# A change to a kernel

A Trainium2 kernel in raw Bass. Each change is traced through the code before it is run; then its result is given, and at the end why.

## The inputs

From the reference program:

~~~python
D_MODEL = 1024
BATCH = 1
SEQ = 256
DEPTH = 1
HEAD_DIM = 64
N_HEADS_FOX = 8
N_HEADS_MOBA = 8
FOX_WIDTH = N_HEADS_FOX * HEAD_DIM
MOBA_WIDTH = N_HEADS_MOBA * HEAD_DIM
MIX_WIDTH = FOX_WIDTH + MOBA_WIDTH
IN_WIDTH = 3 * FOX_WIDTH + 3 * MOBA_WIDTH + N_HEADS_FOX
Q_BLOCK = 128
MOBA_BLOCK = 256
MOBA_TOPK = 3
MOBA_Q_CHUNK = 64
NUM_BUCKETS = 32
MAX_DISTANCE = 128
N_EXPERTS = 32
TOP_K = 4
D_EXPERT = D_MODEL
SWIGLU_LIMIT = 7.0
SWIGLU_ALPHA = 1.702
EXPERT_ROW_BLOCK = 128
RMS_EPS = 1e-6
D_FF = 2816
F_GROUPS = 4
F_GROUP_CH = 128
F_WIDTH = F_GROUPS * F_GROUP_CH
DA_HEADS = 4
DA_HEAD_DIM = 64
DA_V_DIM = 2 * DA_HEAD_DIM
QK_WIDTH = DA_HEADS * 2 * DA_HEAD_DIM
V_WIDTH = DA_HEADS * DA_V_DIM
GATE_WIDTH = 2 * D_MODEL
IN_WIDTH_2 = F_WIDTH + 2 * QK_WIDTH + V_WIDTH + GATE_WIDTH
REL_BUCKETS = 32
REL_MAX_DIST = 128
NORM_EPS = 1e-6
SUBLN_EPS = 1e-5
_drawn_inputs = setup_inputs
def setup_inputs(seed=0):
    out = dict(first_inputs(seed))
    for name, value in second_inputs(seed + 1).items():
        if name != "x":
            out[name + "_2"] = value
    return out
def setup_inputs(seed=0):
    import zlib
    import numpy as np
    out = dict(_drawn_inputs(seed))
    spreads = {}
    factors = {'g_post_ffn': 3.39,
     'b_router': 2.841,
     'b_gate_up': 8.0,
     'b_down': 8.0,
     'ffn1_norm_2': 6.884,
     'mix_norm_2': 4.402,
     'lambda_q2_2': 37.52,
     'lambda_k2_2': 200.0,
     'subln_g_2': 179.325,
     'ffn2_norm_2': 29.562,
     'final_norm_2': 22.516,
     'rel_bias_2': 7.101,
     'lambda_k1_2': 4.118}
    for name, (base, spread) in spreads.items():
        noise = np.random.default_rng([zlib.crc32(name.encode()), seed]).standard_normal(out[name].shape)
        drawn = base * np.exp(spread * noise) if base else spread * noise
        out[name] = jnp.asarray(drawn.astype(out[name].dtype))
    for name, factor in factors.items():
        out[name] = (out[name] * factor).astype(out[name].dtype)
    return out
~~~

## The kernel

This version passes the check below. Parts that the changes do not touch are left out, as marked.

~~~python
import math
from contextlib import ExitStack
import concourse.bass as bass
import numpy as np
from concourse import mybir
F32 = mybir.dt.float32
F32R = mybir.dt.float32r
I32 = mybir.dt.int32
U32 = mybir.dt.uint32
ALU = mybir.AluOpType
ACT = mybir.ActivationFunctionType
AX = mybir.AxisListType.X
# ... lines 13 to 15 left out
D = 1024
KT = D // P
HALF = 512
# ... lines 19 to 66 left out
def two_blocks(nc, a, const1, const2, out):
    with ExitStack() as ctx:
# ... lines 69 to 75 left out
        def sem(name):
            if name not in sems:
                sems[name] = ctx.enter_context(nc.semaphore(name))
            return sems[name]
        PS = ctx.enter_context(nc.psum_tensor("PS", [P, 8, HALF], F32))
        ring = sb("ring", SLOTS * SLAB)
# ... lines 82 to 135 left out
        CUM_PARTS = [part(f"cum_{n}", arena_at, o, T)[:, :] for n, o in (("high", 12992), ("low", 12288))]
# ... lines 137 to 152 left out
        BGU_PARTS = [part(f"bgu_{n}", arena_at, 7680 + HALF * j, HALF)[:, :] for j, n in enumerate(("high", "low"))]
# ... lines 154 to 195 left out
        BIAS_PARTS = [part(f"bias_{n}", arena_at, o, 4 * TT * T)[:, :].rearrange("p (h t k) -> p h t k", h=4, t=TT)
                      for n, o in (("high", 14464), ("low", 0))]
# ... lines 198 to 206 left out
        YTH, YTL = (part(f"fourier_{n}", arena_at, o, 4 * T)[:, :].rearrange("p (h t) -> p h t", h=4)
                    for n, o in (("high", 0), ("low", 1024)))
# ... lines 209 to 269 left out
        pieces = []
        def piece(slab, kind, k0, n0):
            pieces.append((slab, kind, k0, n0))
            return len(pieces) - 1
        def piece_views(p):
            slab, kind, k0, n0 = pieces[p]
            nk, n = (KT, P) if kind == "T" else (2, HALF)
            o = D * (p % 4)
            high, low = (w[:, o:o + D].rearrange("p (k n) -> p k n", k=nk)
                         for w in ((WHf1, WLf1) if slab < MOE0 else (WHf, WLf)))
            return slab_view(slab)[:, k0:k0 + nk, n0:n0 + n], high, low
        def unit(kind, slab, n0, eng, op, dst, tt=0, gate_tile=None, gate=0, guard=0):
            made[eng] += 1
            u = dict(i=len(units), kind=kind, slab=slab, n0=n0, eng=eng, op=op, dst=dst, tt=tt, gate_tile=gate_tile,
                     gate=gate, guard=guard, ordinal=made[eng], pieces=[])
            if kind == "T":
                u["pieces"] = [piece(slab, kind, 0, n0)]
            elif tt == 0:
                u["pieces"] = [piece(slab, kind, k, n0) for k in range(0, KT, 2)]
            else:
                u["pieces"] = units[-1]["pieces"]
            u["ready"] = (sem("piece_mm"), u["pieces"][-1] + 1)
# ... lines 292 to 301 left out
        def q_units(slab, n0, dst, op):
            for j in range(4):
                unit("T", slab, n0 + j * P, "AD"[j % 2], op, dst[:, j, :])
        def v_units(slab, n0, dst):
            for tt in range(TT):
                unit("tok", slab, n0, "AD"[tt], "copy", dst[:, tt, :], tt=tt)
# ... lines 308 to 314 left out
        m1 = mark()
        FORGET, FORGET_SUM = m0[0] + 6, m0[0] + 14
        PIECES0 = len(pieces)
        wo1_pieces = [piece(WOUT, "tok", k, h * HALF) for k in range(0, KT, 2) for h in range(2)]
        wo1_done = len(pieces)
        down_pieces = []
        def ffn_units(base):
            used = [0] * KT
            for j in range(3):
                n = min(KT, FT - j * KT)
                gates = [unit("T", base + 2 * j, t * P, "D", "silu", GS[:, t, :], guard=used[t]) for t in range(n)]
                for t in range(n):
                    unit("T", base + 2 * j + 1, t * P, "D", "mul", FT * len(down_pieces) + j * KT + t,
                         gate_tile=GS[:, t, :], gate=gates[t])
                    used[t] = FT * len(down_pieces) + j * KT + t + 1
            down_pieces.append([[piece(base + 6 + j, "tok", k, h * HALF) for k in range(0, min(KT, FT - j * KT), 2)
                                 for h in range(2)] for j in range(3)])
        ffn_units(FF1)
        m2 = mark()
        v_units(WIN2, 0, U2)
        mu = mark()
        q_units(WIN2, HALF, QT2, "scale")
        q_units(WIN2 + 1, 0, KT2, "copy")
        v_units(WIN2 + 1, HALF, V2)
        mv = mark()
        PIECESV = len(pieces)
        for j in range(2):
            for t in range(KT):
                unit("T", WIN2 + 2 + j, t * P, "D", "sigmoid", SGB[:, t, j, :])
        m3 = mark()
        curves_done = made["curve"]
        HALF_GATES = mv[0] + KT
        branch_pieces = [piece(WFA, "T", 0, j * P) for j in range(KT)]
        wo_pieces = [piece(WOUT2, "tok", k, h * HALF) for k in range(0, KT, 2) for h in range(2)]
        PIECES1 = wo_done = len(pieces)
# ... lines 350 to 360 stand in the diff
        part_full = [slot_full[h // 2] if h % 2 == 0 and h < 2 * SLOTS else sem(f"part{h}_full") for h in range(PARTS)]
        def x_version(k, tt, h=1):
            return TT * (k - 1) + tt + 1 if k < 3 else 2 * TT * (k - 2) + 2 * tt + h + 1
        def xn_half(k, tt, h):
            return 2 * (TT * k + tt) + h + 1
        def sums_done(n, tt, h):
            return 1 + 3 * n + 2 * tt + h + 1
        def done(e, c=INL - 1):
            return INL * e + c + 2
        def before(e):
            return INL * e + 1
        def spare(e, c):
            return INL * (NE + 1) + 2 + (NCH - INL) * e + c - INL
        def spare_sel(e, c):
            return NE + 3 + (NCH - INL) * e + c - INL
        def to_spare(eng, counted):
            for s in counted:
                eng.wait_ge(sem(s), done(NE - 1))
                eng.sem_inc(sem(s), INL)
        def slab_wait(eng, g):
            eng.wait_ge(slot_full[slot_of[g]], full_count[g])
        def part_wait(eng, u):
            h, n = part_use(u)
            eng.wait_ge(part_full[h], n)
        def chunks(eng, count, e, body, counted):
            body(done(e, 0), 0)
            later_chunks(eng, count, e, body, counted)
        def later_chunks(eng, count, e, body, counted):
            def level(c):
                if c == INL:
                    return
                with eng.If(count > CH * c):
                    body(done(e, c), c)
                    level(c + 1)
                with eng.Else():
# ... lines 396 to 404 left out
        def last_piece(u):
            return next(n for n in (PIECES0, wo1_done, PIECESV, PIECES1, len(pieces)) if u["pieces"][-1] < n) - 1
# ... lines 407 to 418 left out
        def down_view(place):
            return part_at(place).rearrange("p (k n) -> p k n", k=KT // 2)
        block = ctx.enter_context(nc.Block())
        @block.sync
        def _(sp):
            def expert_part(j, e, place):
                if j < 4:
                    w = a["w_gate_up"][0, e].rearrange("(p k) n -> p k n", p=P)
                    return part_at(place).rearrange("p (k n) -> p k n", k=KT // 4), w[:, 2 * j:2 * j + 2, :]
                w = a["w_down"][0, e].rearrange("(p k) n -> p k n", p=P)
                return down_view(place), w[:, 4 * (j - 4):4 * (j - 3), :]
            def load_part(u):
                place = part_use(u)[0]
                if u >= PARTS:
                    v = u - PARTS
                    sp.wait_ge(part_mm[v % 6], done(v // 6))
                elif place in (0, 1):
                    sp.wait_ge(*release[ADA[-1]])
                elif place in (2, 3):
                    sp.wait_ge(*release[WOUT])
                elif place in (4, 5):
                    sp.wait_ge(*release[ADA[-2]])
                elif place in (6, 7):
                    sp.wait_ge(sem("piece_mm"), wo1_done)
                else:
                    sp.wait_ge(sem("biased"), 1)
                sp.dma_start(*expert_part(u % 6, u // 6, place)).then_inc(part_full[place], 16)
            def load(g):
                prev = slab_before[g]
                if g == WOUT2:
                    sp.wait_ge(sem("piece_mm"), down_done[0])
                elif g >= FF1 and (prev is None or prev < MOE0):
                    for place in (2 * slot_of[g], 2 * slot_of[g] + 1):
                        v = last_part(place)
# ... lines 453 to 458 stand in the diff
                    sp.dma_start(dst[:, :, 0:HALF], src[:, :, 0:HALF]).then_inc(sem("win_half"), 16)
                    dst, src = dst[:, :, HALF:D], src[:, :, HALF:D]
                if g == WFA:
                    sp.dma_start(dst, rows(a["w_fourier_out_2"][0], 0, 4, 0, D)).then_inc(slot_full[slot_of[g]], 16)
                    dst = slab_view(g)[:, 4:8, :]
                sp.dma_start(dst, src).then_inc(slot_full[slot_of[g]], 16)
            def small(dst, src, s):
                sp.dma_start(dst, src).then_inc(sem(s), 16)
            with nc.allow_non_contiguous_dma(reason="a few small vectors"):
                for g in ADA[0:1]:
                    load(g)
                small(X, a["x"][0].rearrange("(t p) d -> p t d", p=P), "x_in")
                for g in range(1, MOE0):
                    load(g)
                for u in range(2):
                    load_part(u)
                sp.wait_ge(sem("att_mm"), NHEAD // 2)
                small(WR, a["w_router"][0].rearrange("(k p) n -> p k n", p=P), "router_in")
                small(BRR, bass.AP(tensor=a["b_router"].tensor, offset=a["b_router"].offset, ap=[[0, P], [1, NE]]), "router_in")
                for t in range(QUARTERS):
                    small(BGU_RAW[CH * t:CH * (t + 1)].rearrange("p (u n) -> p u n", u=2),
                          a["b_gate_up"][0].rearrange("e (u n) -> e u n", u=2)[:, :, t * QC:(t + 1) * QC], "bgu_in")
                for t in range(QUARTERS):
                    small(BDN[CH * t:CH * (t + 1)], a["b_down"][0], "bdn_in")
            for u in range(2, 6 * NE):
                load_part(u)
            for g in stream[stream.index(FF1):]:
                if g == FF1:
                    with crowded(sp):
                        for j in range(6):
                            sp.wait_ge(part_mm[j], done(NE - 1))
                        with sp.Fori(0, NE) as e:
                            sp.wait_ge(sem("combined"), spare(e, INL) - 1)
                            for j in range(6):
# ... lines 493 to 495 left out
                                sp.dma_start(view, rows_).then_inc(sem("spare_in"), 16)
                        sp.wait_ge(sem("combined"), spare(NE - 1, NCH - 1))
                if g == WOUT2:
                    sp.wait_ge(sem("piece_mm"), down_done[0])
                    sp.dma_start(CS, const2[:, 0:4 * T].rearrange("p (t n) -> p t n", t=TT)).then_inc(sem("four_in"), 16)
                    sp.dma_start(CC, const2[:, 4 * T:5 * T].rearrange("p (a b) -> p a b", a=2)).then_inc(sem("four_in"), 16)
                    for j, n in enumerate(("lambda_q1_2", "lambda_k1_2", "lambda_q2_2", "lambda_k2_2")):
                        sp.dma_start(LAMR[:, j, :], a[n]).then_inc(sem("lam_in"), 16)
                load(g)
            for tt in range(TT):
                for h in range(2):
                    cols = slice(h * HALF, (h + 1) * HALF)
                    sp.wait_ge(sem("result_ready"), 2 * tt + h + 1)
                    sp.dma_start(out[0, tt * P:(tt + 1) * P, cols], XN[:, tt, cols]).then_inc(sem("stored"), 16)
            sp.wait_ge(sem("stored"), 16 * 2 * TT)
        @block.gpsimd
        def _(pool):
# ... lines 513 to 529 left out
                 "vals_in")
            def gate_rows(n, part, g):
                for t in range(QUARTERS):
                    for j, (w, o) in enumerate(((a["b_ada"], part * D), (a[g], 0))):
                        load(GB[n][CH * t:CH * (t + 1), j, :],
                             bass.AP(tensor=w.tensor, offset=w.offset + o + t * QC, ap=[[0, CH], [1, QC]]), "gb_in")
            def gate_spread(n, dst):
                pool.wait_ge(sem("ada_row"), 3 if n == 0 else 6)
                for t in range(QUARTERS):
                    pool.dma_start(gate_dram[n:n + 1, t * QC:(t + 1) * QC], GB[n][CH * t:CH * t + 1, 0, :]).then_inc(sem("gg_out"), 16)
                pool.wait_ge(sem("gg_out"), 16 * QUARTERS * (n + 1))
                load(dst, bass.AP(tensor=gate_dram.tensor, offset=gate_dram.offset + n * D, ap=[[0, P], [1, D]]), f"gg_in_{n}")
            gate_rows(0, 2, "g_post_mix")
            pool.wait_ge(sem("trow_out"), 16)
            for half in CUM_PARTS:
                pool.memset(half.bitcast(F32), 0.0).then_inc(sem("cum_zero"), 1)
            pool.wait_ge(sem("ada_rows_mm"), 3)
            load(TOEP, bass.AP(tensor=toeplitz_dram.tensor, offset=toeplitz_dram.offset,
                               ap=[[1, P], [384, 8], [1, T]]), "toep_in")
            pool.wait_ge(sem("piece_mm"), PIECES0)
            gate_spread(0, GGM)
            step = [0]
            def link(ins):
                step[0] += 1
                ins.then_inc(sem("pool_step"), 1)
                pool.wait_ge(sem("pool_step"), step[0])
            gate_rows(1, 5, "g_post_ffn")
            pool.wait_ge(sem("att_turned"), NHEAD // 2)
            pool.wait_ge(sem("buckets"), 1)
            link(pool.tensor_copy(BK, BKX))
            pool.sem_inc(sem("pool_kept"), 1)
            link(pool.memset(BIAS2, 0.0))
            pool.sem_inc(sem("pool_kept"), 1)
            gate_spread(1, GGF)
            pool.wait_ge(sem("piece_mm"), wo1_done)
# ... lines 565 to 570 stand in the diff
        @block.scalar
        def _(act):
            def load(dst, src, s):
                act.dma_start(dst, src).then_inc(sem(s), 16)
            for r, n in ((R_C, "c"), (R_GPM, "g_pre_mix"), (R_GPF, "g_pre_ffn"), (R_F1, "ffn1_norm_2"), (R_MN, "mix_norm_2"),
                         (R_F2, "ffn2_norm_2"), (R_ADA, "b_ada"), (R_SUB, "subln_g_2")):
                rows_of = a[n].rearrange("o (k p) -> (o k) p", p=P)
                load(VROWS[r:r + rows_of.shape[0]], rows_of, "vec_in")
            load(K1[:, :], const1[:, C_ID:C_ID + P], "k_in")
            load(OH, const1[0:NE, C_OH:C_OH + T], "oh_in")
            load(RB1, a["rel_bias"], "oh_in")
            load(IOTA[:, :], const1[:, C_IOTA:C_IOTA + P], "tri_in")
            load(TRI, const1[:, C_TRI:C_TRI + 2 * T].rearrange("p (t n) -> p t n", t=TT), "tri_in")
            def f(out_, in_, func=ACT.Copy, **kw):
                return nc.scalar.activation(out_, in_, func, **kw)
            root_loads = [0]
            def load_root():
                o = 90 + root_loads[0]
                f(ST[0:1, o:o + 1], ones[0:1, 0:1], ACT.Sqrt)
                root_loads[0] += 1
            split = [0]
            def split_until(p):
                while split[0] <= p:
                    q = split[0]
                    if q == 0:
                        act.wait_ge(sem("win_half"), 16)
                    elif q == 4 or pieces[q][0] != pieces[q - 1][0]:
                        slab_wait(act, pieces[q][0])
                    if q >= 4:
                        act.wait_ge(sem("piece_mm"), q - 3)
                    w, high, _ = piece_views(q)
                    f(high, w).then_inc(sem("split_high"), 1)
                    split[0] += 1
            def finish(u):
                act.wait_ge(sem("unit_D"), u["ordinal"])
# ... lines 606 to 609 left out
            def copy_units(u0, u1):
                waiting = None
                for u in units[u0:u1]:
                    split_until(min(u["pieces"][-1] + 3, last_piece(u)))
                    if u["op"] in SUMMED:
# ... lines 615 to 619 left out
                        continue
# ... lines 621 to 623 left out
                    if u["eng"] != "A":
                        continue
# ... lines 626 to 634 left out
            def norm(k, scale, bias):
                for tt in range(TT):
                    if k > 2 and tt and scale is not None:
                        split_until(split[0])
# ... lines 639 to 660 left out
            def norm_columns(k, scale, bias):
                if k >= 2:
                    split_until(split[0])
# ... lines 664 to 700 left out
            def post_norms_and_norm(scale, bias):
# ... lines 702 to 709 left out
                split_until(split[0])
# ... lines 711 to 814 left out
            for g in range(4):
                if g:
                    split_until(PIECESV + g - 1)
# ... lines 818 to 847 left out
            copy_units(mv[0], HALF_GATES)
            act.wait_ge(sem("sub_turned"), 2)
            f(OTH[:, 2:4, :], PS[:, 7, :].rearrange("p (h t) -> p h t", h=2), scale=ST[:, 73:74]).then_inc(sem("sub_sb"), 1)
            copy_units(HALF_GATES, m3[0])
            for j in range(KT):
                split_until(branch_pieces[j] + 4)
                act.wait_ge(sem("merged"), j + 1)
                f(MH[:, j, :], MSUM[j % 2]).then_inc(sem("merged_high"), 1)
            split_until(wo_done - 1)
            load_root()
            norm(4, VC[:, R_F2:R_F2 + 8], None)
            copy_units(m3[0], m4[0])
            split_until(len(pieces) - 1)
            load_root()
            norm(5, None, None)
        @block.tensor
        def _(pe):
            mm = nc.tensor.matmul
            def three(out_, lhs, rhs, first, last, **kw):
                mm(out_, lhs[0], rhs[0], start=first, stop=False, **kw)
                mm(out_, lhs[0], rhs[1], start=False, stop=False, **kw)
                return mm(out_, lhs[1], rhs[0], start=False, stop=last, **kw)
            def pair(bank, high, low, k, first, last):
                mm(PS[:, bank, :].rearrange("p (a t) -> p a t", a=2), high, HT_PAIR[:, :, k, :], start=first, stop=False,
                   skip_group_check=True)
                return mm(PS[:, bank, 0:T], low, HT_PAIR[:, 0, k, :], start=False, stop=last, skip_group_check=True)
            def keep_on(n, bank):
                for _ in range(n):
                    mm(PS[:, bank, HALF - P:HALF], ident, ident, start=True, stop=True, skip_group_check=True)
            def tok_rows(p, tt, parts, kt0, bank, first, last):
                _, high, low = piece_views(p)
                t0 = slice(tt * P, (tt + 1) * P)
                for k in range(2):
                    ins = three(PS[:, bank, :], [x[:, kt0 + k, t0] for x in parts], (high[:, k, :], low[:, k, :]),
# ... lines 882 to 888 stand in the diff
            def sum_rows(todo, parts, last_kt, ready=None):
                for p, kt0, h in todo[:-4]:
                    if ready is not None:
                        pe.wait_ge(sem(ready), kt0 + 2)
                    tok_piece(p, parts, kt0, lambda tt: 4 + 2 * tt + h, kt0 == 0, kt0 == last_kt)
                done_behind = {0: 1, 1: 2, 3: 1}
                for tt in range(TT):
# ... lines 896 to 902 stand in the diff
                        if tt == 1 and n in done_behind:
                            ins.then_inc(sem("piece_mm"), done_behind[n])
                        elif n >= 2:
                            ins.then_inc(sem("first_rows_mm"), 1)
            def unit_products(u0, u1, x, fresh=None):
                for u in units[u0:u1]:
                    new = fresh is not None and u["i"] - u0 < (1 if u["kind"] == "T" else 2)
                    if u["i"] >= 4:
                        prev = units[u["i"] - 4]
# ... lines 912 to 918 stand in the diff
                                pe.wait_ge(sem("ht_low"), KT * (fresh - 2) + max(k + 1, 2))
                            if u["op"] in SUMMED:
                                ins = pair(u["i"] % 4, high[:, k, :], low[:, k, :], k, k == 0, k == KT - 1)
                            else:
                                ins = three(PS[:, u["i"] % 4, 0:T], (high[:, k, :], low[:, k, :]), [part[:, k, :] for part in x],
                                            k == 0, k == KT - 1)
                        ins.then_inc(sem("piece_mm"), 1)
                    elif u["tt"] == 1:
                        for n, p in enumerate(u["pieces"]):
                            if new:
                                pe.wait_ge(sem("ht_low"), KT * (fresh - 2) + max(2 * n + 2, 4))
                            tok_piece(p, x, 2 * n, lambda tt: (u["i"] - 1 + tt) % 4, n == 0, n == 3)
            def turn_norm(k):
                for tt in range(TT):
                    keep_on(KEEP_ROWS[k][tt], 2)
                    for kt in range(KT):
                        if kt % (KT // 2) == 0:
                            pe.wait_ge(sem("xn"), xn_half(k, tt, kt // (KT // 2)))
                        o = (kt % 2) * T + tt * P
                        ins = nc.tensor.transpose(PS[:, kt // 2, o:o + P], XN[:, tt, kt * P:(kt + 1) * P], ident)
                        if tt == 1 and kt % 2:
                            ins.then_inc(sem("norm_turned"), 1)
            def norm(k):
                turn_norm(k)
                if k >= 2:
                    keep_on(KEEP_COLUMNS[k], 4)
                    return
                pe.wait_ge(sem("ht_A"), 4 * (k + 1))
                pe.wait_ge(sem("ht_D"), 4 * (k + 1))
            def ada_rows(part):
                slab_wait(pe, ADA[part])
                if part:
                    pe.wait_ge(sem("ada_row"), part)
                bank = ADA_BANK[part]
# ... lines 953 to 1037 left out
                for seg, (kt, to, first, last) in enumerate(((0, slice(0, P), True, True), (0, slice(P, T), True, False),
                                                             (1, slice(P, T), False, True))):
                    for n in range(2):
                        ins = mm(PS[DH * n:DH * (n + 1), MIX_BANK[p], to], V[kind][:, kt, col + DH * n:col + DH * (n + 1)],
                                 PRT[:, n, seg * P:(seg + 1) * P], start=first, stop=last)
                ins.then_inc(sem("att_mixed"), 1)
            def turn_pair(p):
                pe.wait_ge(sem("att_norm"), p + 1)
                if p == 0:
                    pe.wait_ge(sem("unit_A"), m1[1])
                    pe.wait_ge(sem("unit_D"), m1[2])
                if p:
                    pe.wait_ge(sem("att_turned_sb"), p)
                for n in range(2):
                    for c in range(3):
                        ins = nc.tensor.transpose(PS[:, 2 + n, c * P:(c + 1) * P], PR[p % 2][:, n, c * P:(c + 1) * P], ident)
                ins.then_inc(sem("att_turned"), 1)
            pairs = NHEAD // 2
            parts_at = {3: 3, 5: 4, 8: 5}
            for p in range(pairs + 1):
                if p < pairs:
                    scores(p)
                if p in parts_at:
                    (ada_sums if parts_at[p] in ADA_SUM else ada_rows)(parts_at[p])
                if p >= 2:
                    mix(p - 2)
                if p >= 1:
                    turn_pair(p - 1)
            todo = [(p, n // 2 * 2, n % 2) for n, p in enumerate(wo1_pieces)]
            pe.wait_ge(sem("mix_low"), pairs - 2)
            pe.wait_ge(sem("att_exp"), pairs)
            pe.wait_ge(sem("ada_row"), 6)
            for p, kt0, h in todo[:-4]:
                tok_piece(p, (MIXH, HTH), kt0, lambda tt: 4 + 2 * tt + h, kt0 == 0, False)
            mix(pairs - 1)
# ... lines 1073 to 1079 stand in the diff
                        ins.then_inc(sem("piece_mm"), 1)
                if tt == 0:
                    ins.then_inc(sem("first_rows_mm"), 1)
            turn_norm(1)
            pe.wait_ge(sem("router_in"), 32)
            for k in range(KT):
                t = k % QUARTERS
                pe.wait_ge(sem("ht_A" if k % 4 >= 2 else "ht_D"), 4 + k // 4 * 2 + k % 2 + 1)
                ins = mm(PS[CH * t:CH * (t + 1), 4, 0:T], WR[:, k, :], HT[:, k, :], start=k < QUARTERS, stop=k >= QUARTERS)
            ins.then_inc(sem("router_part_mm"), 1)
            def tokens(tt, h):
                for k in range(4):
                    ins = nc.tensor.transpose(PS[:, 2 * tt + h, k * P:(k + 1) * P], HT[:, 4 * h + k, tt * P:(tt + 1) * P], ident)
                ins.then_inc(sem("htok_mm"), 1)
            tokens(0, 0)
            pe.wait_ge(sem("router_part"), 1)
            for tt in range(TT):
                ins = mm(PS[:, 6 + tt, 0:NE], RPART[:, tt * P:(tt + 1) * P], FOUR_ID, start=True, stop=True)
            ins.then_inc(sem("router_mm"), 1)
            tokens(0, 1)
            tokens(1, 0)
            keep_on(4, 4)
            pe.wait_ge(sem("chosen"), 1)
            mm(PS[:, 5, 0:NE], TRI[:, 0, 0:P], MK[:, 0, :], start=True, stop=True)
            mm(PS[:, 5, NE:2 * NE], TRI[:, 0, P:T], MK[:, 0, :], start=True, stop=False)
            mm(PS[:, 5, NE:2 * NE], TRI[:, 1, P:T], MK[:, 1, :], start=False, stop=True)
            mm(PS[0:1, 5, 2 * NE:3 * NE], ones[:, 0:1], MK[:, 0, :], start=True, stop=False)
            mm(PS[0:1, 5, 2 * NE:3 * NE], ones[:, 0:1], MK[:, 1, :], start=False, stop=True).then_inc(sem("rank_mm"), 1)
            tokens(1, 1)
            pe.wait_ge(sem("gates_made"), 1)
            for tt in range(TT):
                for t in range(QUARTERS):
                    ins = mm(PS[CH * t:CH * (t + 1), 6, tt * P:(tt + 1) * P], GT[:, tt, 0:NE], ident, start=True, stop=True)
            ins.then_inc(sem("gates_mm"), 1)
            for s in ("xt_mm", "first_quarter_mm", "first_half_mm", "third_quarter_mm", "gate_up_mm", "sgt_mm", "half_down_mm",
# ... lines 1115 to 1274 left out
            pe.wait_ge(sem("four_in"), 32)
            pe.wait_ge(sem("unit_A"), mu[1])
            pe.wait_ge(sem("unit_D"), mu[2])
            for g in range(5):
                if g < 4:
                    if g >= 2:
                        pe.wait_ge(sem("four_pos_sb"), g - 1)
                    for st in range(TT):
                        ins = mm(PS[:, 4 + g % 2, :], U2[:, st, g * P:(g + 1) * P], CS[:, st, :], start=st == 0, stop=st == 1)
                    ins.then_inc(sem("four_pos_mm"), 1)
                if g >= 1:
                    h = g - 1
                    pe.wait_ge(sem("four_pos_sb"), h + 1)
                    if h >= 2:
                        pe.wait_ge(sem("four_sb"), h - 1)
                    for c in range(2):
                        ins = mm(PS[:, 6 + h % 2, 0:T], CC[:, c, :], GF[h % 2][:, c * T:(c + 1) * T], start=c == 0, stop=c == 1)
                    ins.then_inc(sem("four_mm"), 1)
            pe.wait_ge(sem("unit_A"), mv[1])
            pe.wait_ge(sem("unit_D"), mv[2])
            pe.wait_ge(sem("diff_ready"), 2)
            pe.wait_ge(sem("four_sb"), 4)
            mm(PS[:, 7, 0:1], ones[0:1, :], ST[0:1, 79:80], start=True, stop=True).then_inc(sem("lam_mm"), 1)
            def two_scores(t):
                h, qt, into = t // 2, t % 2, [PS[:, b, 0:T] for b in DIFF_BANKS[t % 2]]
                if t >= 2:
                    pe.wait_ge(sem("diff_exp"), t - 1)
                for c in range(2):
                    o = slice(DH * c, DH * (c + 1))
                    mm(into[c], QT2[o, h, qt * P:(qt + 1) * P], KT2[o, h, :], start=True, stop=False)
                for c in range(2):
                    for n, bias in enumerate(BIAS_PARTS):
                        ins = mm(into[c], ID_R2, bias[:, h, qt, :], start=False, stop=n == 1)
                ins.then_inc(sem("diff_mm"), 1)
            def first_gate(half):
# ... lines 1310 to 1316 stand in the diff
                if half:
                    ins.then_inc(sem("piece_mm"), 1)
            assert units[mv[0]]["i"] % 4 in DIFF_BANKS[0]
            pe.wait_ge(sem("diff_ready"), 1)
            for t in range(8 + 3):
                if t < 8:
                    two_scores(t)
                if t >= 3:
                    s = t - 3
                    pe.wait_ge(sem("diff_turned_sb"), s + 1)
                    for kt in range(2):
                        ins = mm(PS[:, 4 + s % 2, (s // 2) * P:(s // 2 + 1) * P], PT2[:, s % 2, kt * P:(kt + 1) * P],
                                 V2[:, kt, (s // 2) * P:(s // 2 + 1) * P], start=kt == 0, stop=kt == 1)
                    ins.then_inc(sem("diff_mixed"), 1)
                if 2 <= t < 10:
                    s = t - 2
                    pe.wait_ge(sem("diff_norm"), s + 1)
                    if s >= 2:
                        pe.wait_ge(sem("diff_turned_sb"), s - 1)
                    for kt in range(2):
                        ins = nc.tensor.transpose(PS[:, 6 + s % 2, kt * P:(kt + 1) * P],
                                                  PD[s % 3][:, 0, kt * P:(kt + 1) * P], ident)
                    ins.then_inc(sem("diff_turned"), 1)
                if t in (8, 9):
                    first_gate(t - 8)
            pe.wait_ge(sem("diff_exp"), 8)
            unit_products(mv[0] + 1, HALF_GATES, (HTH, HTL))
            pe.wait_ge(sem("sub_scales"), 3)
            pe.wait_ge(sem("diff_turned_sb"), 8)
            for h in range(4):
                for tt in range(TT):
                    o = (h % 2) * T + tt * P
                    ins = nc.tensor.transpose(PS[:, 6 + h // 2, o:o + P], ON[:, tt, h, :], ident)
                if h % 2:
                    ins.then_inc(sem("sub_turned"), 1)
            unit_products(HALF_GATES, m3[0], (HTH, HTL))
            pe.wait_ge(sem("fourier_low"), 1)
            pe.wait_ge(sem("sub_sb_D"), 2)
            for j, p in enumerate(branch_pieces):
                if j < 4:
# ... lines 1357 to 1363 stand in the diff
                    ins = three(PS[:, j % 4, k // 4 * T:(k // 4 + 1) * T], (high[:, k, :], low[:, k, :]), src,
                                k % 4 == 0, k % 4 == 3)
                ins.then_inc(sem("piece_mm"), 1)
            sum_rows([(p, n // 2 * 2, n % 2) for n, p in enumerate(wo_pieces)], (MH, ML), KT - 2, "merged_low")
            norm(4)
            unit_products(m3[0], m4[0], (HTH, HTL), fresh=4)
            down_products(1)
        @block.vector
        def _(dve):
            v = nc.vector
            step = [0]
            def link(ins):
                step[0] += 1
                ins.then_inc(sem("dve_step"), 1)
                dve.wait_ge(sem("dve_step"), step[0])
            def stt(out_, in0, scalar, in1, op0, op1):
                return v.scalar_tensor_tensor(out=out_, in0=in0, scalar=scalar, in1=in1, op0=op0, op1=op1)
            split = [0]
# ... lines 1382 to 1387 stand in the diff
                    w, high, low = piece_views(q)
                    v.tensor_tensor(low, w, high, ALU.subtract).then_inc(sem("split_low"), 1)
                    split[0] += 1
            def hidden_low(tile, n):
                dve.wait_ge(sem("hid_high"), n + 1)
                v.tensor_tensor(HL[:, n % FT, :], tile, HH[:, n % FT, :], ALU.subtract).then_inc(sem("hid_low"), 1)
            def ada_terms(part, k0, k1):
                done_before = KT * (part - 2)
                if k0 == 0:
                    slab_wait(dve, ADA[part])
                w = slab_view(ADA[part])
                for k in range(k0, k1):
                    if k == 0:
                        ins = v.tensor_scalar(ADA_SUM[part], w[:, k, :], COND[:, k:k + 1], None, ALU.mult)
                    else:
                        dve.wait_ge(sem("ada_terms"), done_before + k)
                        ins = stt(ADA_SUM[part], w[:, k, :], COND[:, k:k + 1], ADA_SUM[part], ALU.mult, ALU.add)
                    ins.then_inc(sem("ada_terms"), 1)
            def copy_units(u0, u1):
                waiting = None
                for u in units[u0:u1]:
                    if u["op"] != "mul" and waiting:
                        hidden_low(*waiting)
                        waiting = None
                    split_to, first = min(u["pieces"][-1] + 3, last_piece(u)), PS[:, u["i"] % 4, 0:T]
                    if u["op"] in SUMMED:
                        second = second_of(u)
                        dve.wait_ge(sem("unit_second"), u["second"])
                        if u["op"] == "mul":
                            link(v.tensor_tensor(second, first, second, ALU.add))
                            dve.wait_ge(sem("unit_curve"), u["gate"])
                            v.tensor_tensor(u["gate_tile"], second, u["gate_tile"], ALU.mult).then_inc(sem("unit_D"), 1)
                        else:
                            v.tensor_tensor(u["dst"], first, second, ALU.add).then_inc(sem("unit_D"), 1)
                        split_until(split_to)
# ... lines 1423 to 1426 left out
                        continue
                    split_until(split_to)
                    if u["eng"] != "D":
                        continue
# ... lines 1431 to 1460 left out
            def norm(k, scale, bias, add=None):
                for tt in range(TT):
                    if add is not None:
                        add(tt, 0)
                        if tt:
                            split_until(split[0])
# ... lines 1467 to 1472 left out
            def norm_columns(k, scale, bias):
                if k < 2:
                    dve.wait_ge(sem("ada_cols"), 2 * (k + 1))
                if k >= 2:
                    split_until(split[0])
                    for kt in range(KT):
                        dve.wait_ge(sem("ht_high"), KT * (k - 2) + (kt | 1) + 1)
                        stt(HTL[:, kt, :], PS[:, kt // 2, (kt % 2) * T:(kt % 2 + 1) * T], scale[:, kt:kt + 1],
                            HTH[:, kt, :], ALU.mult, ALU.subtract).then_inc(sem("ht_low"), 1)
# ... lines 1482 to 1490 left out
                if k == 0:
                    for half in range(2):
                        dve.wait_ge(sem("ht1_high"), half + 1)
                        ks = slice(half * KT // 2, (half + 1) * KT // 2)
                        v.tensor_tensor(HTL[:, ks, :], HT[:, ks, :], HTH1[:, ks, :], ALU.subtract).then_inc(sem("ht1_low"), 1)
# ... lines 1496 to 1499 left out
                    dve.wait_ge(sem("piece_mm"), wo1_done)
# ... lines 1501 to 1527 left out
            def distances():
# ... lines 1529 to 1533 left out
                for tt in range(TT):
                    ins = v.tensor_scalar(REL[:, tt, :], POS_HF[:, 0:T], POS_HF[:, T + tt:T + tt + 1], 65536.0,
                                          ALU.subtract, ALU.mult)
                link(ins)
                for tt in range(TT):
                    ins = stt(REL[:, tt, :], POS_LF[:, 0:T], POS_LF[:, T + tt:T + tt + 1], REL[:, tt, :], ALU.subtract, ALU.add)
# ... lines 1540 to 1595 left out
            stt(FEX[:, 0, :], PS[:, 7, 0:16], 0.0, FEX[:, 1, :], ALU.max, ALU.subtract).then_inc(sem("forget_dve"), 1)
# ... lines 1597 to 1599 left out
            v.tensor_tensor(FEX[:, 1, :], FEX[:, 1, :], FEX[:, 0, :], ALU.subtract).then_inc(sem("forget_log"), 1)
# ... lines 1601 to 1607 left out
            high, low = (half[0:8] for half in CUM_PARTS)
            link(v.tensor_scalar(high, PS[0:8, 7, 0:T], -1.0, None, ALU.mult))
            stt(low, PS[0:8, 7, 0:T], -1.0, high, ALU.mult, ALU.subtract).then_inc(sem("att_ready"), 1)
# ... lines 1611 to 1616 left out
            def mix_low(j):
                dve.wait_ge(sem("mix_high"), j + 1)
                v.tensor_tensor(HTH[:, j, :], PS[:, MIX_BANK[j], 0:T], MIXH[:, j, :], ALU.subtract).then_inc(sem("mix_low"), 1)
# ... lines 1620 to 1656 left out
            v.tensor_tensor(BGU_PARTS[1], BGU_RAW, BGU_PARTS[0], ALU.subtract).then_inc(sem("bgu_low"), 1)
# ... lines 1658 to 1799 left out
            split_until(split[0])
# ... lines 1801 to 1803 left out
            for h in range(4):
                copy_units(m1[0] + 10 + h if h else m1[0], m1[0] + 11 + h)
                high, low = BIAS_PARTS
                link(v.tensor_copy(high[:, h], BIAS2[:, h]))
                ins = v.tensor_tensor(low[:, h], BIAS2[:, h], high[:, h], ALU.subtract)
# ... lines 1809 to 1820 left out
            link(v.tensor_tensor(ST[0:1, 78:79], ST[0:1, 76:77], ST[0:1, 77:78], ALU.subtract))
            v.tensor_scalar(ST[0:1, 79:80], ST[0:1, 78:79], -1.0, -LAMBDA_INIT, ALU.mult, ALU.add).then_inc(sem("diff_ready"), 1)
            for g in range(4):
# ... lines 1824 to 1827 left out
                if g:
                    split_until(PIECESV + g - 1)
# ... lines 1830 to 1856 left out
            v.tensor_tensor(YTL, YT, YTH, ALU.subtract).then_inc(sem("fourier_low"), 1)
# ... lines 1858 to 1861 left out
            stt(OTL[:, 0:2, :], two_heads[0], ST[:, 73:74], OTH[:, 0:2, :], ALU.mult, ALU.subtract).then_inc(sem("sub_sb_D"), 1)
            dve.wait_ge(sem("sub_sb"), 1)
            stt(OTL[:, 2:4, :], two_heads[1], ST[:, 73:74], OTH[:, 2:4, :], ALU.mult, ALU.subtract).then_inc(sem("sub_sb_D"), 1)
            copy_units(HALF_GATES, m3[0])
            dve.wait_ge(sem("unit_curve"), curves_done)
            def merged_low(j):
                dve.wait_ge(sem("merged_high"), j + 1)
                v.tensor_tensor(ML[:, j, :], MSUM[j % 2], MH[:, j, :], ALU.subtract).then_inc(sem("merged_low"), 1)
            for j in range(KT):
                dve.wait_ge(sem("piece_mm"), branch_pieces[j] + 1)
# ... lines 1872 to 1882 left out
            split_until(len(pieces) - 1)
# ... lines 1884 to 1911 left out
~~~

## The check

Each version is built for the chip and then run in the instruction-level simulator with its race detector on. The run must end, and the outputs must be finite and agree with the reference within bounds. A version can fail by a data race, a semaphore race, a deadlock, NaN or inf, wrong values, a read of memory that it has not written, or a refusal by the build. The simulator fills memory that was never written with NaN and refuses most reads of bytes that still belong to an earlier tile. The race detector takes semaphore waits and drains, with what follows from them, as order. Queue order serves between TensorE's matmuls and transposes, except in the row-tile case below; on another engine it does not order a compute instruction's write after an earlier compute instruction's read, whatever the distance. It also counts as data races, when nothing orders them, two engines on one PSUM bank and 32-partition quadrant, reads included; two matmuls from different row tiles of one tiling mode into one bank and quadrant; and two Pool instructions in which different Q7 cores both read or both write the same 16 partitions, the cores being counted from each operand's start partition. A wait on an engine's compute instruction covers its earlier compute instructions. Most reads of SBUF or PSUM bytes last written under another tensor's name are refused, padding included.

## Change 1, to the kernel above

~~~diff
--- before.py
+++ after.py
@@ -350,11 +350,16 @@
         ffn_units(FF2)
         m4 = mark()
         down_done = [dp[2][-1] + 1 for dp in down_pieces]
+        POOL_SPLITS = [p for p in range(PIECESV + 4, wo_pieces[0]) if p % 3 == 1]
+        def low_of(p):
+            by_pool = len([q for q in POOL_SPLITS if q <= p])
+            return (sem("pool_low"), by_pool) if p in POOL_SPLITS else (sem("split_low"), p + 1 - by_pool)
         release = {}
         for n, g in enumerate(ADA):
             release[g] = (sem("ada_terms"), KT * (n - 1)) if n in ADA_SUM else (sem("ada_rows_mm"), n + 1)
         for p, (slab, *_) in enumerate(pieces):
-            release[slab] = (sem("split_low"), p + 1)
+            release[slab] = low_of(p)
+        pool_release = {pieces[p][0]: low_of(p) for p in POOL_SPLITS}
         part_mm = [sem(n) for n in ("first_quarter_mm", "first_half_mm", "third_quarter_mm", "gate_up_mm",
                                     "half_down_mm", "expert_down_mm")]
         slot_full = [sem(f"slot{s}_full") for s in range(SLOTS)]
@@ -453,6 +458,8 @@
                         sp.wait_ge(part_mm[v % 6], done(v // 6))
                 elif prev is not None:
                     sp.wait_ge(*release[prev])
+                    if prev in pool_release:
+                        sp.wait_ge(*pool_release[prev])
                 src = sources[g]
                 dst = slab_view(g)[:, 0:src.shape[1], 0:src.shape[2]]
                 if g == WIN[0]:
@@ -565,6 +572,10 @@
             link(pool.memset(SGT[1][0], 0.0))
             link(pool.memset(YS[0], 0.0))
             pool.sem_inc(sem("pool_kept"), 1)
+            for q in POOL_SPLITS:
+                pool.wait_ge(sem("split_high"), q + 1)
+                w, high, low = piece_views(q)
+                nc.gpsimd.tensor_tensor(low, w, high, ALU.subtract).then_inc(sem("pool_low"), 1)
             pool.wait_ge(sem("x_ver"), x_version(4, 1))
             load(FNR, bass.AP(tensor=a["final_norm_2"].tensor, offset=a["final_norm_2"].offset, ap=[[0, P], [1, D]]),
                  "fnr_in")
@@ -882,7 +893,7 @@
                                 first and k == 0, last and k == 1, skip_group_check=True)
                 return ins
             def tok_piece(p, parts, kt0, bank_of, first, last):
-                pe.wait_ge(sem("split_low"), p + 1)
+                pe.wait_ge(*low_of(p))
                 for tt in range(TT):
                     ins = tok_rows(p, tt, parts, kt0, bank_of(tt), first, last)
                 ins.then_inc(sem("piece_mm"), 1)
@@ -896,7 +907,7 @@
                     for n in (0, 2, 1, 3):
                         p, kt0, h = todo[-4:][n]
                         if tt == 0:
-                            pe.wait_ge(sem("split_low"), p + 1)
+                            pe.wait_ge(*low_of(p))
                             if ready is not None:
                                 pe.wait_ge(sem(ready), kt0 + 2)
                         ins = tok_rows(p, tt, parts, kt0, 4 + 2 * tt + h, kt0 == 0, kt0 == last_kt)
@@ -912,7 +923,7 @@
                         pe.wait_ge(sem("unit_" + prev["eng"]), prev["ordinal"])
                     if u["kind"] == "T":
                         p = u["pieces"][0]
-                        pe.wait_ge(sem("split_low"), p + 1)
+                        pe.wait_ge(*low_of(p))
                         _, high, low = piece_views(p)
                         for k in range(KT):
                             if new:
@@ -1073,7 +1084,7 @@
             for tt in range(TT):
                 for p, kt0, h in todo[-4:]:
                     if tt == 0:
-                        pe.wait_ge(sem("split_low"), p + 1)
+                        pe.wait_ge(*low_of(p))
                         pe.wait_ge(sem("mix_low"), kt0 + 2)
                     ins = tok_rows(p, tt, (MIXH, HTH), kt0, 4 + 2 * tt + h, False, kt0 == KT - 2)
                     if tt == 1:
@@ -1310,7 +1321,7 @@
                 u = units[mv[0]]
                 _, high, low = piece_views(u["pieces"][0])
                 if half == 0:
-                    pe.wait_ge(sem("split_low"), u["pieces"][0] + 1)
+                    pe.wait_ge(*low_of(u["pieces"][0]))
                     pe.wait_ge(sem("diff_exp"), 7)
                 for k in range(KT // 2 * half, KT // 2 * (half + 1)):
                     ins = pair(u["i"] % 4, high[:, k, :], low[:, k, :], k, k == 0, k == KT - 1)
@@ -1357,7 +1368,7 @@
                     pe.wait_ge(sem("unit_D"), units[m3[0] - 4 + j]["ordinal"])
                 else:
                     pe.wait_ge(sem("merged"), j - 3)
-                pe.wait_ge(sem("split_low"), p + 1)
+                pe.wait_ge(*low_of(p))
                 _, high, low = piece_views(p)
                 for k in range(KT):
                     src = [x[:, k % 4, :] for x in ((YTH, YTL) if k < 4 else (OTH, OTL))]
@@ -1382,6 +1393,9 @@
             def split_until(p):
                 while split[0] <= p:
                     q = split[0]
+                    if q in POOL_SPLITS:
+                        split[0] += 1
+                        continue
                     dve.wait_ge(sem("split_high"), q + 1)
                     if q >= 4:
                         dve.wait_ge(sem("piece_mm"), q - 3)
~~~

### Trace

1. Hunks in order.
 - 350: new `POOL_SPLITS` (pieces from `PIECESV + 4` up to `wo_pieces[0]`, p % 3 == 1). `low_of(p)` gives `pool_low` or a reduced `split_low` count. `release[slab]` is rebuilt from `low_of`; `pool_release` is new.
 - 453: SP's `load` waits on `release[prev]`, then on `pool_release[prev]`.
 - 565: Pool makes the low halves of its pieces from slab and high half.
 - 882, 896, 912, 1073, 1310, 1357: PE's waits become `low_of(p)`.
 - 1382: DVE skips Pool's pieces.

2. Piece numbers, counted from `PIECESV` = V, since the first block's unit lines are left out. The gates are `for j in range(2): for t in range(KT)` on slabs WIN2+2 and WIN2+3. A T unit makes one piece, so these are V..V+7 and V+8..V+15. `branch_pieces` on WFA are V+16..V+23. `wo_pieces` start at V+24. If the first block is six groups of four, PIECES0 = 24 and wo1 ends at 32. FF1 gives 44 unit pieces and 22 down pieces, to 98. WIN2 and WIN2+1 give 16 more, so V = 114. Then `POOL_SPLITS` = 118, 121, 124, 127, 130, 133, 136.

3. Are PE's counts right? For p = 117, by_pool = 0 and the wait is `split_low` 118. For 118 it is `pool_low` 1. For 119, by_pool = 1 and the wait is `split_low` 119; DVE has then incremented for 0..117 and 119, which is 119 times. For 136 it is `pool_low` 7. For 137 it is `split_low` 131, equal to 138 pieces less 7. Each semaphore has one incrementing engine, and the counts agree.

4. Can Pool overwrite a low half that PE still reads? Pool writes `low` at `D * (p % 4)`, used last by piece p - 4. Pool waits only `split_high` q + 1, but the scalar engine's split of q did `act.wait_ge(sem("piece_mm"), q - 3)` first. For 121 that is `piece_mm` 118, so piece 117 has been multiplied and its low half read. The chain closes this. The slab's arrival reaches Pool the same way, through `slab_wait(act, ...)` at the slab's first piece.

5. Can the high half be overwritten under Pool? The split of 125 waits `piece_mm` 122, and PE reached piece 121 only after `pool_low` 2. That is ordered.

6. Is the Pool instruction legal? Its three operands are SBUF views with the shapes DVE uses, none in PSUM. The Trainium skill's GPSIMD page allows an elementwise `tensor_tensor` there, only slower. Successive Pool instructions write different quarters of the low buffer, and none reads another's output, so the page's warning about cores running apart does not bite.

7. Does Pool's place in its queue deadlock? Before the loop it waits for `wo1_done`, and the memsets follow. After it comes `pool.wait_ge(sem("x_ver"), x_version(4, 1))`, value 12, made only after the wo pieces of block two. Nothing in the printed lines between needs Pool. DVE's skip does not block: `split[0] += 1; continue`. No cycle appears.

8. Now the release of slabs. `for p, (slab, *_) in enumerate(pieces): release[slab] = low_of(p)` keeps the last piece's entry. Formerly it was `split_low` p + 1, which covered every DVE read of that slab. What if the last piece belongs to Pool? The last pieces are V+7, V+15 and V+23, whose residues mod 3 are V+1, V and V+2. All three residues occur, so exactly one slab ends in a Pool piece, whatever V is. With V = 114 it is 121, the end of WIN2+2.

9. For that slab `release` = (`pool_low`, 2), and `pool_release` is also (`pool_low`, 2), because 121 is its last Pool piece as well. SP therefore waits for nothing from DVE. But DVE executes `v.tensor_tensor(low, w, high, ALU.subtract)` for 119 and 120, reading `w` from this very slab.

10. Does Pool's subtract of 121 imply DVE's subtract of 120 in another way? Pool 121 follows `split_high` 122. The scalar engine's split of 121 waits `piece_mm` 118, meaning 117 is multiplied, which covers DVE up to 117 only. In `copy_units` the scalar engine splits to `u["pieces"][-1] + 3`, so it reaches 121 at the start of the unit of piece 118. Lines 615 to 619 are left out. Even if they wait there for the unit of 117 through `finish`, `unit_D` of that unit is raised by DVE's add before its `split_until(120)`. DVE had then split through 119 only. The unit of 118 needs `split_to` 121 after its own add, again later. So DVE's 120 is behind none of Pool's predecessors.

11. Is the slot reloaded, and with which other waits? Second-block FF2 brings nine more slabs (six gate/up, three down). WOUT2 waits only `down_done[0]`, which fits a previous occupant from FF1; the slots of WIN2 onward are then reused by FF2 slabs. The exact `slab_before` table is left out. For the load with prev = WIN2+2, SP's earlier waits concern slabs consumed earlier, such as WIN2+1 with `split_low` 114. None reaches DVE's 120. The load then issues `sp.dma_start(dst, src)` over the slab.

12. Could PE's use of 120 supply the order? PE waits `split_low` 120 for piece 120, but SP does not wait on PE in this branch. Pool does not either. The DMA write of the slot and DVE's read of piece 120 at the same bytes stay unordered. For the other two slabs, the last piece is DVE's (129 and 137) and `pool_release` adds Pool's 127 and 136, so both readers are covered.

13. Weighing. Piece counts, buffer rotation, operand legality and queue places hold. One slab's release has lost its DVE readers: at WIN2+2, `pool_low` 2 stands in for a DVE read of the slab that may still be pending. A detector that follows semaphore order should report the DMA into that slot against DVE's read. The values may well come out right, since the DMA is slow to land, but the order is missing on every schedule. Forecast: a data race; the remaining doubt is the unseen slot table.

Verdict before the run: it fails with a data race (chance of passing: 10 in 100).

### Result

The version failed with a data race.

~~~text
RaceCondition: Single-core race (core 0)
WRITE(ring) without proper synchronization with prior op READ(ring) which is DVE instruction #1191, but this WRITE is only synchronized with DVE instructions through #1190. The current op is SDMA packets on HWDGE queue of SP (qSPDynamicHW) engines 0,1,2,3,4,5,6,7,8,9,10,11,12,13,14,15 (#234 on engine 0).
Prior Instruction I-21146 : DVE TensorTensor wait:S[piece_mm]>=116 out=[dt.float32r@weights_low_65_set+3072:[[4096, 128], [1, 1024]]] in=[dt.float32@ring_set+17024:[[32768, 128], [1024, 8], [1, 128]], dt.float32r@weights_high_64_set+3072:[[4096, 128], [1, 1024]]] op=AluOpType.subtract  update:S[split_low]++1
Current Instruction I-593 :  SP DMACopy wait:S[pool_low]>=2 out=[dt.float32@ring_set+16384:[[32768, 128], [1024, 4], [1, 1024]]] in=[dt.float32@in_w_fourier_out_2_set:[[1024, 128], [131072, 4], [1, 1024]]] queue=qSPDynamicHW mode=Copy oob_is_err=True cce_op=AluOpType.bypass single_packet=False ant_dge_precooked=True  update:S[slot2_full]+=16
~~~

## Trying a fix

Step 9 found this. DVE #1191 waits `piece_mm` 116, so it is piece 119, and it reads the WIN2+2 slab at ring 16384 + 5 * 128. SP's `w_fourier_out_2` load into that slot waits only `pool_low` 2. `release` must keep the slab's last DVE piece.

~~~diff
--- before.py
+++ after.py
@@ -359,5 +359,6 @@
             release[g] = (sem("ada_terms"), KT * (n - 1)) if n in ADA_SUM else (sem("ada_rows_mm"), n + 1)
         for p, (slab, *_) in enumerate(pieces):
-            release[slab] = low_of(p)
+            if p not in POOL_SPLITS:
+                release[slab] = low_of(p)
         pool_release = {pieces[p][0]: low_of(p) for p in POOL_SPLITS}
         part_mm = [sem(n) for n in ("first_quarter_mm", "first_half_mm", "third_quarter_mm", "gate_up_mm",
~~~

WIN2+2 is now released by `split_low` 120, which covers DVE's pieces 119 and 120, and by `pool_release` at `pool_low` 2. Slabs ending in 129 and 137 keep their pair of waits, and every slab still has a DVE piece. DVE reaches 120 without the new slab, so no cycle arises. A race hidden later, in left-out lines around Pool's longer queue, remains the main doubt. Chance of passing: 86 in 100.

The patched version passed the check.

The run confirms that waits on DVE's last piece and on Pool's last piece order the WFA load, and that no second fault was hidden behind the race; the patched version was not run on a chip. The patch cures the fault. It gives up nothing of the change: all seven Pool pieces stay with Pool. No other printed place needs mending, since the slabs that end in 129 and 137 already had both waits.

## Why change 1 failed

Between a DMA and another engine's compute instruction the race detector takes only semaphore waits and drains, with what follows from them, as order, so a DMA that overwrites a slab needs a wait that covers each engine's last read of it. Before the change `release` for this slab was `split_low` 122, which counted every DVE read. The Trainium skill's architecture overview calls unsynced concurrent access to the same memory a real hazard, so a late DVE on a chip could subtract from WFA's bytes.

The trace in hindsight. The forecast of a data race was right. Steps 8 and 9 decided it: `release` and `pool_release` hold the same wait for the slab that ends in piece 121.

Step 11 is false, for this slab, in "the slots of WIN2 onward are then reused by FF2 slabs": the racing load is WFA, from `in_w_fourier_out_2`, into slot 2.

Step 10 supposed a wait in left-out lines 615 to 619, under which "DVE had then split through 119 only". The message shows 119 itself unordered, so no such order reached the load; the conclusion about 120 stands without it.

The ring offset confirms V = 114, and the counts of seven Pool pieces and of `split_low` 131 hold by recount. The message also settles the doubt over the unseen slot table for this load. Step 13's remark that the values may come out right is a guess that no run tested.

To carry over. When part of a buffer's readers move to another engine, check that every release of the buffer is still ordered, by its own wait or through other waits, after the last read of each engine, especially where a table keeps only the last entry.
